# A change to a kernel

A Trainium2 kernel in Tile for eight cores. Each change is traced through the code before it is run; then its result is given, and at the end why.

## The inputs

From the reference program:

~~~python
D_MODEL = 1024
BATCH = 1
SEQ = 512
DEPTH = 1
GRID_W = 64
HEAD_DIM = 64
ATTN_HEADS = 8
ATTN_KV_HEADS = 2
ATTN_GROUP = ATTN_HEADS // ATTN_KV_HEADS
ROPE_THETA = 10000.0
Q_BLOCK = 128
HGRN_HEADS = 8
HGRN_KEY_DIM = 64
HGRN_VAL_DIM = 64
HGRN_CHUNK = 32
ATTN_WIDTH = ATTN_HEADS * HEAD_DIM
KV_WIDTH = ATTN_KV_HEADS * HEAD_DIM
HGRN_KW = HGRN_HEADS * HGRN_KEY_DIM
HGRN_VW = HGRN_HEADS * HGRN_VAL_DIM
D_FF = 2816
NORM_EPS = 1e-6
IN_SPLITS = (ATTN_WIDTH, KV_WIDTH, KV_WIDTH, HGRN_KW, HGRN_KW, HGRN_KW, HGRN_VW, HGRN_VW, D_MODEL, D_MODEL)
IN_WIDTH = 3 * KV_WIDTH + ATTN_WIDTH - KV_WIDTH + 3 * HGRN_KW + 2 * HGRN_VW + 2 * D_MODEL
kernel_name = "hybrid_gqa_axial_hgrn2_macaron"
_drawn_inputs = setup_float32
def setup_float32(seed: int = 0) -> dict:
    key = jax.random.key(0)
    ks = jax.random.split(key, 20)
    f32 = jnp.float32
    def w(k, shape, fan_in):
        return jax.random.normal(k, shape, f32) * (fan_in ** -0.5)
    def gain(k, shape):
        return 1.0 + 0.02 * jax.random.normal(k, shape, f32)
    return {
        "x": jax.random.normal(ks[0], (BATCH, SEQ, D_MODEL), f32),
        "ffn1_norm_g": gain(ks[1], (DEPTH, D_MODEL)),
        "ffn1_w_gate": w(ks[2], (DEPTH, D_MODEL, D_FF), D_MODEL),
        "ffn1_w_up": w(ks[3], (DEPTH, D_MODEL, D_FF), D_MODEL),
        "ffn1_w_down": w(ks[4], (DEPTH, D_FF, D_MODEL), D_FF),
        "mix_norm_g": gain(ks[5], (DEPTH, D_MODEL)),
        "w_in": w(ks[6], (DEPTH, D_MODEL, IN_WIDTH), D_MODEL),
        "q_norm_g": gain(ks[7], (DEPTH, HEAD_DIM)),
        "k_norm_g": gain(ks[8], (DEPTH, HEAD_DIM)),
        "hgrn_lb_logits": 0.1 * jax.random.normal(ks[9], (2, DEPTH + 1, HGRN_KW), f32),
        "hgrn_out_norm_g": gain(ks[10], (DEPTH, HGRN_VW)),
        "w_branch_attn": w(ks[11], (DEPTH, ATTN_WIDTH, D_MODEL), ATTN_WIDTH),
        "w_branch_hgrn": w(ks[12], (DEPTH, HGRN_VW, D_MODEL), HGRN_VW),
        "w_out": w(ks[13], (DEPTH, D_MODEL, D_MODEL), D_MODEL),
        "ffn2_norm_g": gain(ks[14], (DEPTH, D_MODEL)),
        "ffn2_w_gate": w(ks[15], (DEPTH, D_MODEL, D_FF), D_MODEL),
        "ffn2_w_up": w(ks[16], (DEPTH, D_MODEL, D_FF), D_MODEL),
        "ffn2_w_down": w(ks[17], (DEPTH, D_FF, D_MODEL), D_FF),
        "final_norm_g": gain(ks[18], (D_MODEL,)),
    }
def setup_float32(seed=0):
    import zlib
    import numpy as np
    out = dict(_drawn_inputs(seed))
    spreads = {}
    factors = {'ffn1_norm_g': 5.869,
     'mix_norm_g': 5.759,
     'q_norm_g': 8.0,
     'k_norm_g': 8.0,
     'hgrn_lb_logits': 8.0,
     'hgrn_out_norm_g': 8.0,
     'ffn2_norm_g': 7.548,
     'final_norm_g': 2.91}
    for name, (base, spread) in spreads.items():
        noise = np.random.default_rng([zlib.crc32(name.encode()), seed]).standard_normal(out[name].shape)
        drawn = base * np.exp(spread * noise) if base else spread * noise
        out[name] = __import__('jax').numpy.asarray(drawn.astype(out[name].dtype))
    for name, factor in factors.items():
        out[name] = (out[name] * factor).astype(out[name].dtype)
    return out
def setup_inputs():
    return {k: jnp.asarray(v).astype(jnp.bfloat16) for k, v in setup_float32(0).items()}
~~~

## The kernel

This version passes the check below. Parts that the changes do not touch are left out, as marked.

~~~python
import numpy as np
import ml_dtypes
import concourse.bass as bass
from concourse import mybir
from concourse.libnrt import PhysicalAddress, logical_to_physical_core_id, get_dma_mask_from_physical
BF = mybir.dt.bfloat16
F16 = mybir.dt.float16
F32 = mybir.dt.float32
AF = mybir.ActivationFunctionType
OP = mybir.AluOpType
AX = mybir.AxisListType
EPS = 1e-6
def input_shard_spec():
    w4 = ("core_b", "hbm")
    return {
        "x": (None, "core_a", None),
        "ffn1_w_gate": (None, None, w4), "ffn1_w_up": (None, None, w4), "ffn1_w_down": (None, w4, None),
        "ffn2_w_gate": (None, None, w4), "ffn2_w_up": (None, None, w4), "ffn2_w_down": (None, w4, None),
        "w_branch_attn": (None, None, "hbm"), "w_branch_hgrn": (None, None, "hbm"),
        "w_out": (None, "hbm", None),
        "hgrn_lb_logits": (None, None, "hbm"), "hgrn_out_norm_g": (None, "hbm"),
    }
def peer(arm, lg):
    base = arm.logical - arm.logical % 8
    ph = logical_to_physical_core_id(base + lg, arm.node_id_4)
    pa = PhysicalAddress.from_phys(ph, arm.node_id_4)
    return pa, get_dma_mask_from_physical(arm.pa.phys, ph)
def count(arm, lg):
    base = arm.logical - arm.logical % 8
    ph = logical_to_physical_core_id(base + lg, arm.node_id_4)
    return bin(get_dma_mask_from_physical(ph, arm.pa.phys)).count("1")
# ... lines 32 to 49 left out
def rope_consts():
    pos = np.arange(512, dtype=np.float32)
    inv = (np.float32(10000.0) ** (-np.arange(16, dtype=np.float32) / 16)).astype(np.float32)
    ang = np.concatenate([np.floor(pos / 64)[:, None] * inv, (pos % 64)[:, None] * inv], axis=1)
    return np.concatenate([np.cos(ang), np.sin(ang)], axis=1).astype(np.float32)
def kernel(tc, ins, outs):
    nc = tc.nc
    V, A, T, G, SP = nc.vector, nc.scalar, nc.tensor, nc.gpsimd, nc.sync
# ... lines 58 to 63 left out
    d_pair = nc.inline_tensor((np.tile(eye[:32, :32], (4, 4))).astype(np.float32), name="c_pair")
    d_rope = nc.inline_tensor(rope_consts(), name="c_rope")
    SYNC = mybir.DependencyInfo(mybir.DependencyClass.Sync, mybir.DependencyReason.DATA)
    with tc.sbuf_pool(name="w", bufs=1) as wp, tc.psum_pool(name="ps", bufs=5) as pp:
        def sb(shape, dt, name, tag=None):
            return wp.tile(shape, dt, name=name, tag=tag or name)
        def bank(name, dt=F32, hold=False):
            return pp.tile([128, 512] if dt == F32 else [128, 1024], dt, name=name, tag="hold" if hold else "bank", bufs=3 if hold else 5)
        gates = {}
        def load(out, in_, gate=None):
            d = SP.dma_start(out=out, in_=in_)
            if gate is not None:
                gates.setdefault(gate, []).append(d)
            return d
        def mark(gate, inst):
            for d in gates.pop(gate, ()):
                tc.add_manual_dep(d.ins, inst.ins.name, SYNC, reason="load window " + gate)
# ... lines 81 to 83 left out
        d1 = sb([128, 6, 1024], BF, "d1", tag="w2")
        ident = sb([128, 128], BF, "ident")
# ... lines 86 to 94 left out
        A.dma_start(out=ident[:], in_=d_id[:, :])
# ... lines 96 to 109 left out
        def wslice(o, w):
            for t_, o_, w_ in wsec.values():
                if o_ <= o < o_ + w_:
                    return t_[:, :, o - o_:o - o_ + w]
        wv = ins["w_in"][0].rearrange("(k p) n -> p k n", p=128)
        def load_in(dst, off, width, gate=None, part=None):
            lo, n = part or (0, width)
            load(wslice(dst, width)[:, :, lo:lo + n], wv[:, :, bass.ds(hh * width + off + lo, n)], gate)
# ... lines 118 to 137 left out
        hng = sb([128, 256], BF, "hng")
# ... lines 139 to 146 left out
        for t_, nm in ((wba, "w_branch_attn"), (wbh, "w_branch_hgrn")):
            load(t_[:, 0:2, :], ins[nm][0][bass.ds(hh * 256, 256), :].rearrange("(k p) n -> p k n", p=128), "g3")
            load(t_[:, 2:4, :], ins[nm][0][bass.ds((1 - hh) * 256, 256), :].rearrange("(k p) n -> p k n", p=128), "g3")
        wo = sb([128, 4, 1024], BF, "wo")
        wov = ins["w_out"][0].rearrange("(k p) n -> p k n", p=128)
        for k in range(0, 4, 2):
            load(wo[:, k:k + 2], wov[:, k:k + 2], "g3")
        g2v = ins["ffn2_w_gate"][0].rearrange("(k p) n -> p k n", p=128)
        u2v = ins["ffn2_w_up"][0].rearrange("(k p) n -> p k n", p=128)
        gu2 = sb([128, 2, 8, 704], BF, "gu2", tag="w0")
        for c in range(2):
            for i, v_ in enumerate((g2v, u2v)):
                load(gu2[:, i, :, 352 * c:352 * c + 352], v_[:, :, 352 * c:352 * c + 352], ("g3", "g4", "g5", "g6")[2 * c + i])
        d2 = sb([128, 6, 1024], BF, "d2", tag="w2")
        dd2 = ins["ffn2_w_down"][0]
        load(d2[:, 0:5, 0:512], dd2[0:640, 0:512].rearrange("(k p) n -> p k n", p=128), "g7")
        load(d2[0:64, 5, :], dd2[640:704, :], "g7")
        load(d2[:, 0:5, 512:1024], dd2[0:640, 512:1024].rearrange("(k p) n -> p k n", p=128), "g7")
        fng = sb([128, 256], BF, "fng")
        pairm = sb([128, 128], F32, "pairm")
        for c in range(4):
            load(fng[32 * c:32 * c + 32, :], ins["final_norm_g"][256 * c:256 * c + 256].partition_broadcast(32), "g7")
        load(pairm[:], d_pair[:, :], "g7")
        ra1 = [sb([128, 512], BF, f"ra1{n}") for n in range(2)]
        rb1 = [sb([128, 512], BF, f"rb1{n}") for n in range(2)]
# ... lines 172 to 175 left out
        r2 = [sb([128, 512], BF, f"r2{n}") for n in range(2)]
# ... lines 177 to 182 left out
        ones = sb([128, 128], F32, "ones")
        wu = sb([128, 512], BF, "wu")
        V.memset(wu[:], 0.0)
        G.memset(nhalf[:], -0.5)
        rc2 = sb([128, 3], F32, "rc2")
        re2 = sb([128, 3], F32, "re2")
        for i_, f_ in enumerate((1.0, 4.0)):
            G.memset(rc2[:, i_:i_ + 1], f_ / 1024)
            G.memset(re2[:, i_:i_ + 1], f_ * EPS)
        G.memset(ones[:], 1.0)
        G.memset(rs[:, :, :, :, 0:64], 0.0)
        G.memset(rs[:, :, :, :, 64:66], 1.0)
        G.memset(outb[0][:], 0.0)
        G.memset(outb[1][:], 0.0)
        def rstd_of(ss, n, scale, name, eng=None):
            o = sb([128, n], F32, name)
            (eng or G).tensor_scalar(out=o[:], in0=ss, scalar1=scale, scalar2=EPS, op0=OP.mult, op1=OP.add)
            G.tensor_tensor(out=o[:], in0=o[:], in1=nhalf[:, 0:n], op=OP.pow)
            return o
        with tc.collective(replica_groups=[list(range(8))],
                           shared_outs=[ra1[0][:], ra1[1][:], rb1[0][:], rb1[1][:], kv[:], rs[:], oa[:], oh[:], r2[0][:], r2[1][:], hxo[:], ryo[:], x2r[:], r3[0][:], r3[1][:], outb[0][:], outb[1][:]], sems=22) as cc, \
                tc.manual_schedule(engines={mybir.EngineType.PE, mybir.EngineType.Activation, mybir.EngineType.DVE, mybir.EngineType.Pool}):
            sem = cc.sems
            POOL = [mybir.EngineType.Pool]
            LAG, NLOC = 3, 5
# ... lines 208 to 210 left out
            def switch(lag=LAG):
                idx = len(sent)
                sent.append({})
                lo, done[0] = done[0], max(done[0], idx - lag + 1)
                for arm in tc.SwitchCoreId(POOL, n=128):
                    key = (arm.logical, arm.pa.phys)
                    for i_ in range(lo, idx - lag + 1):
                        drain(arm, key, i_)
                    yield (arm, idx, key)
            def drain(arm, key, i):
                if i >= 0 and sent[i].get(key):
                    n_, srcs = sent[i][key]
                    cc.wait_inc(local[i % NLOC], n_, acquire_for_writing=srcs, block_collective=True)
            def send(ctx, lg, dst, src, s):
                arm, idx, key = ctx
                pa, mask = peer(arm, lg)
                cc.remote_dma(dst, src, remote_sem=s, pid=pa.pnc, routing_id=pa.rid, dma_engine_mask=mask, local_sem=local[idx % NLOC])
                n_, srcs = sent[idx].get(key, (0, []))
                sent[idx][key] = (n_ + bin(mask).count("1"), srcs + [src])
            def warm(n, name, hold=True):
                b_ = bank(name, hold=hold)
                for _ in range(n):
                    T.matmul(b_[:], lhsT=wu[:, 0:128], rhs=wu[:], start=True, stop=True)
            blk = (V.partition_id() // 2) % 2
            warm(9, "wua")
            gp = bank("gp", BF)
            gains = sb([128, 24], F32, "gains")
            T.transpose(gp[:, 0:24], gain_r[:, :], ident[0:24, 0:24])
            A.activation(gains[:], gp[:, 0:24], AF.Copy)
            junk = sb([128, 1024], BF, "junk")
            junk2 = sb([128, 1024], BF, "junk2", tag="j2")
# ... lines 242 to 244 left out
            for j in range(2):
                for k in range(8):
                    o_ = 256 * (k % 4) + 128 * j
                    T.transpose(px[k // 4][:, o_:o_ + 128], xin[:, j, 128 * k:128 * k + 128], ident[:])
            for q_ in range(2):
                V.tensor_tensor(out=xT[:, 2 * q_:2 * q_ + 2].rearrange("p k j t -> p k (j t)"), in0=px[0][:, 512 * q_:512 * q_ + 512].rearrange("p (k t) -> p k t", k=2),
                                in1=gains[:, 2 * q_:2 * q_ + 2].unsqueeze(2).to_broadcast([128, 2, 256]), op=OP.mult)
            for k in range(4):
                A.activation(xT[:, 4 + k].rearrange("p j t -> p (j t)"), px[1][:, 256 * k:256 * k + 256], AF.Copy, scale=gains[:, 4 + k:5 + k])
            warm(3, "wub")
            A.activation(junk[:], xin[:, 0, :], AF.Square, accum_out=ss1[:, 0:1])
            V.scalar_tensor_tensor(out=junk2[:], in0=xin[:, 1, :], scalar=1.0, in1=xin[:, 1, :], op0=OP.mult, op1=OP.mult, accum_out=ss1[:, 1:2])
            rs1 = rstd_of(ss1[:], 2, 1.0 / 1024, "rs1")
            dg = sb([128, 2, 128], F32, "dg")
            for j in range(2):
                V.tensor_scalar(out=dg[:, j, :], in0=ident[:], scalar1=rs1[:, j:j + 1], scalar2=None, op0=OP.mult)
            R = sb([128, 256], F32, "R")
            hT = sb([128, 6, 256], BF, "hT", tag="b3")
            sg = sb([128, 6, 256], BF, "sg", tag="a3")
            gs = sb([128, 6, 256], F32, "gs", tag="g6")
            for c in range(3):
                blks = [(2 * c, 128), (2 * c + 1, 128 if c < 2 else 64)]
                bg = bank(f"bg{c}")
                bu = bank(f"bu{c}")
                parts = [(128, 2 * c, 2)] if c < 2 else [(128, 4, 1), (64, 5, 1)]
                vw = lambda b_, mw, m, nb_: b_[0:mw, 256 * (m - 2 * c):256 * (m - 2 * c) + 256 * nb_].rearrange("p (a t) -> p a t", a=nb_)
                rbc = lambda mw, nb_: R[0:mw, :].unsqueeze(1).to_broadcast([mw, nb_, 256])
                for w_, b_ in ((0, bg), (1, bu)):
                    for i, (m, mw) in enumerate(blks):
                        for k in range(8):
                            o_ = 128 * m
                            T.matmul(b_[0:mw, 256 * i:256 * i + 256], lhsT=gu1[:, w_, k, o_:o_ + mw], rhs=xT[:, k].rearrange("p j t -> p (j t)"),
                                     start=(k == 0), stop=(k == 7))
                    if c == 0 and w_ == 1:
# ... lines 279 to 300 left out
            p1 = sb([128, 2, 1024], BF, "p1", tag="a4")
            for j in range(2):
                for n in range(2):
                    c_ = slice(512 * n, 512 * n + 512)
                    bd = bank(f"bd{j}{n}", hold=True)
                    for m in range(6):
                        mw = 128 if m < 5 else 64
                        mm = T.matmul(bd[:], lhsT=hT[0:mw, m, 128 * j:128 * j + 128], rhs=d1[0:mw, m, 512 * n:512 * n + 512],
                                      start=(m == 0), stop=(j == 0 and m == 5))
                        if j == 1 and n == 0 and m == 0:
                            mark("g0", mm)
                    if j == 1:
                        T.matmul(bd[:], lhsT=ident[:], rhs=ra1[n][:], start=False, stop=True)
                    sc_ = 1.0 if j == 0 else 0.5
                    A.activation(p1[:, j, c_], bd[:], AF.Copy, scale=sc_)
                    for ctx in switch():
                        arm = ctx[0]
                        lg = arm.logical % 8
                        if j == 0:
                            send(ctx, lg ^ 2, ra1[n][:], p1[:, 0, c_], sem[0 if n == 0 else 13 + 6])
                            cc.wait_inc(sem[0 if n == 0 else 13 + 6], count(arm, lg ^ 2), acquire=[ra1[n][:]])
                        else:
                            send(ctx, lg ^ 1, rb1[n][:], p1[:, 1, c_], sem[1 if n == 0 else 12])
                            cc.wait_inc(sem[1 if n == 0 else 12], count(arm, lg ^ 1), acquire=[rb1[n][:]])
                if j == 0:
                    A.activation(lbt[:], lbd[:].rearrange("p a b -> p (a b)"), AF.Tanh, scale=0.5)
                    V.tensor_scalar(out=lbt[:], in0=lbt[:], scalar1=-0.25, scalar2=-0.25, op0=OP.mult, op1=OP.add)
            def col(s_, o, w):
                return s_[o // 512][:, o % 512:o % 512 + w] if isinstance(s_, list) else s_[:, o:o + w]
            def sum_exchange(srcs, gcol, name, gate=None, gate_at=0, halves=True):
                hx = sb([128, 8, 128], BF, name)
                bs = [bank(name + "a"), bank(name + "b")]
                bx = [bank(name + "c", hold=True), bank(name + "d", hold=True)]
                last = len(srcs) - 1
                for i, s_ in enumerate(srcs):
                    for q_ in range(2):
                        for k in range(4 * q_, 4 * q_ + 4):
                            mm = T.matmul(bs[q_][:, 128 * (k % 4):128 * (k % 4) + 128], lhsT=col(s_, 128 * k, 128), rhs=ident[:],
                                          start=(i == 0 and k % 4 == 0), stop=(i == last), skip_group_check=True)
                            if gate and i == gate_at and k == 0:
                                mark(gate, mm)
                        if i == last and q_ == 0 and halves:
                            T.matmul(bx[0][:], lhsT=ident[:], rhs=col(s_, 0, 512), start=False, stop=True, skip_group_check=True)
                    for q_ in range(2):
                        if not (i == last and q_ == 0 and halves):
                            T.matmul(bx[q_][:], lhsT=ident[:], rhs=col(s_, 512 * q_, 512), start=(i == 0), stop=(i == last), skip_group_check=True)
                for q_ in range(2):
                    V.tensor_tensor(out=hx[:, 4 * q_:4 * q_ + 4, :], in0=bs[q_][:].rearrange("p (k t) -> p k t", k=4),
                                    in1=gains[:, gcol + 4 * q_:gcol + 4 * q_ + 4].unsqueeze(2).to_broadcast([128, 4, 128]), op=OP.mult)
                ss = sb([128, 2], F32, name + "ss")
                for q_ in range(2):
                    A.activation(junk[:, 512 * q_:512 * q_ + 512], bx[q_][:], AF.Square, accum_out=ss[:, q_:q_ + 1])
                rr_ = sb([128, 2], F32, name + "r")
                V.scalar_tensor_tensor(out=rr_[:], in0=ss[:, 0:1].to_broadcast([128, 2]), scalar=ss[:, 1:2], in1=rc2[:, 0:2], op0=OP.add, op1=OP.mult)
                V.tensor_tensor(out=rr_[:], in0=rr_[:], in1=re2[:, 0:2], op=OP.add)
                G.tensor_tensor(out=rr_[:], in0=rr_[:], in1=nhalf[:, 0:2], op=OP.pow)
                xb = sb([128, 1024], BF, name + "x", tag="j2" if name == "hx2" else name + "x")
                return hx, rr_, xb, bx
            hx1, rx2, x1, bx1 = sum_exchange([xin[:, 1, :], p1[:, 1, :], rb1], 8, "hx1", "g1", 1)
            rx, rxh = rx2[:, 0:1], rx2[:, 1:2]
            def proj(o, w, b_, lo=0):
                for k in range(8):
                    mm = T.matmul(b_[:, lo:lo + w], lhsT=hx1[:, k, :], rhs=wslice(o, w)[:, k, :], start=(k == 0), stop=(k == 7))
                return mm
# ... lines 365 to 398 left out
            def rope(E_, lo, n, tb):
                a_ = akq[:, lo:lo + n, :]
                if tb == 0:
                    E_.tensor_tensor(out=ra[:, lo:lo + n, :], in0=a_, in1=ropeA[:, tb, :].unsqueeze(1).to_broadcast([128, n, 64]), op=OP.mult)
                for half in range(2):
                    E_.tensor_tensor(out=rb[:, lo:lo + n, 32 * half:32 * half + 32], in0=akq[:, lo:lo + n, 32 - 32 * half:64 - 32 * half],
                                     in1=ropeB[:, tb, 32 * half:32 * half + 32].unsqueeze(1).to_broadcast([128, n, 32]), op=OP.mult)
# ... lines 406 to 446 left out
            def kmm(d, p):
                bk = bank(f"bk{d}{p}")
                mm = T.matmul(bk[:], lhsT=lf[:, 256 * d + 128 * p:256 * d + 128 * p + 128], rhs=hcs[:, d, 0:512], start=True, stop=True)
                A.activation(eK[:, d, p, :], bk[:], AF.Exp)
                return mm
# ... lines 452 to 490 left out
            mx = sb([128, 4], F32, "mx")
# ... lines 492 to 495 left out
            P = sb([128, 4, 512], F16, "P", tag="a4")
            PT = sb([128, 4, 4, 128], F16, "PT", tag="b4")
            q12 = sb([128, 2, 2, 2, 128], BF, "q12", tag="q12x")
            kK = sb([128, 2, 2, 4, 128], BF, "kK", tag="g6")
            bg_ = bank("pg", hold=True)
            proj(1408, 256, bg_)
            eg = sb([128, 256], F32, "eg", tag="ehx")
            A.activation(eg[:], bg_[:, 0:256], AF.Exp, scale=nrx[:, 0:1])
            A.activation(eg[:], eg[:], AF.Ln, bias=1.0)
            A.activation(eg[:], eg[:], AF.Exp, scale=-1.0)
            def kq(d):
                for p in range(2):
                    V.tensor_tensor(out=kK[:, d, p], in0=eK[:, d, p, :].rearrange("q (n s) -> q n s", n=4),
                                    in1=qkT[:, 2 + 2 * d + p, :].unsqueeze(1).to_broadcast([128, 4, 128]), op=OP.mult)
                    (V if d == 0 else G).tensor_tensor(out=q12[:, d, p], in0=eQ[:, d, p, :].rearrange("q (a t) -> q a t", a=2),
                                    in1=qkT[:, p, :].unsqueeze(1).to_broadcast([128, 2, 128]), op=OP.mult)
            bsa = []
            def score(hd):
                e, p = hd % 2, hd // 2
                b_ = bank(f"sa{hd}")
                bsa.append(b_)
                T.matmul(b_[:], lhsT=qT[64 * e:64 * e + 64, p, :], rhs=kv[64 * e:64 * e + 64, :, 0:128], start=True, stop=True)
                V.tensor_reduce(out=mx[:, hd:hd + 1], in_=b_[:], axis=AX.X, op=OP.max)
            def nbexp(pr):
                V.scalar_tensor_tensor(out=nb[:, 2 * pr:2 * pr + 2], in0=mx[:, 2 * pr:2 * pr + 2], scalar=-1.0, in1=qsc[:, 2 * pr:2 * pr + 2], op0=OP.mult, op1=OP.mult)
                for hd in range(2 * pr, 2 * pr + 2):
                    A.activation(P[:, hd, :], bsa[hd][:], AF.Exp, scale=qsc[:, hd:hd + 1], bias=nb[:, hd:hd + 1], accum_out=sums[:, hd:hd + 1])
            st = sb([128, 2, 2, 64], F32, "st")
            S = sb([128, 2, 2, 64], BF, "S")
            def dec(i):
                return rs[:, i, :, :, 64:65].to_broadcast([128, 2, 2, 64])
            V.tensor_scalar(out=qsc[:], in0=rq[:], scalar1=0.125, scalar2=None, op0=OP.mult)
            kq(0)
            score(0)
            score(1)
            sc = [bank("sce"), bank("sco")]
            def smm(d):
                for p in range(2):
                    for n in range(4):
                        for e in range(2):
                            i = 2 * p + d
                            T.matmul(sc[e][:, 128 * i + 32 * n:128 * i + 32 * n + 32], lhsT=kK[64 * e:64 * e + 64, d, p, n, :],
                                     rhs=q12[64 * e:64 * e + 64, d, p, 0, 32 * n:32 * n + 32], start=True, stop=True)
            smm(0)
            nbexp(0)
            score(2)
            kq(1)
            G.tensor_tensor(out=st[:], in0=rs[:, 0, :, :, 0:64], in1=dec(1), op=OP.mult)
            G.tensor_tensor(out=st[:], in0=st[:], in1=rs[:, 1, :, :, 0:64], op=OP.add)
            G.tensor_tensor(out=st[:], in0=st[:], in1=dec(2), op=OP.mult)
            G.tensor_tensor(out=S[:], in0=st[:], in1=rs[:, 2, :, :, 0:64], op=OP.add)
            sgn = sb([128, 256], F32, "sgn", tag="sgx")
            V.scalar_tensor_tensor(out=sgn[:], in0=bg_[:, 0:256], scalar=rx, in1=eg[:], op0=OP.mult, op1=OP.mult)
            G.tensor_tensor(out=sgn[:], in0=sgn[:], in1=hng[:], op=OP.mult)
            bga = bank("pga", hold=True)
            proj(1664, 512, bga)
            score(3)
            smm(1)
            nbexp(1)
            sT = sb([128, 2, 2, 2, 128], BF, "sT", tag="thx")
            def mask(e):
                V.scalar_tensor_tensor(out=sT[:, e].rearrange("q p d t -> q p (d t)"), in0=sc[e][:].rearrange("q (p x) -> q p x", p=2), scalar=1e30,
                                       in1=msk[:].rearrange("q d t -> q (d t)").unsqueeze(1).to_broadcast([128, 2, 256]), op0=OP.min, op1=OP.mult)
            def pt(pr):
                bt = bank(f"bt{pr}", F16)
                for i in range(8):
                    hd, j = 2 * pr + i // 4, i % 4
                    T.transpose(bt[:, 128 * i:128 * i + 128], P[:, hd, 128 * j:128 * j + 128], ident16[:])
                return bt
            mask(0)
            mask(1)
            bgb = bank("pgb", hold=True)
            def gbh(lo):
                for k in range(lo, lo + 4):
                    T.matmul(bgb[:], lhsT=hx1[:, k, :], rhs=wslice(2176, 512)[:, k, :], start=(k == 0), stop=(k == 7))
            gbh(0)
            bt0 = pt(0)
            V.tensor_copy(PT[:, 0:2].rearrange("q a b c -> q (a b c)"), bt0[:])
            bh = [bank("bhe"), bank("bho")]
            for e in range(2):
                for p in range(2):
                    hd = 2 * p + e
                    o_ = bh[e][:, 64 * p:64 * p + 64]
                    for d in range(2):
                        T.matmul(o_, lhsT=sT[:, e, p, d, :], rhs=hi[:, 64 * hd:64 * hd + 64], start=(d == 0 and p == 0), stop=False, skip_group_check=True)
            for p in range(2):
                for e in range(2):
                    for d in range(2):
                        mm = T.matmul(bh[e][:, 64 * p:64 * p + 64], lhsT=q12[64 * e:64 * e + 64, d, p, 1, :], rhs=S[64 * e:64 * e + 64, d, p, :],
                                      start=False, stop=(d == 1), skip_group_check=True)
            so = sb([128, 2, 2, 64], F32, "so")
            sso = sb([128, 4], F32, "sso")
            of = sb([128, 2, 2, 64], F32, "of", tag="ehx")
            bhv = [bh[e][:, 0:128].rearrange("q (p x) -> q p x", p=2) for e in range(2)]
            for e in range(2):
                A.activation(so[:, :, e, :], bhv[e], AF.Square)
            V.tensor_reduce(out=sso[:], in_=so[:].rearrange("q a b c -> q (a b) c"), axis=AX.X, op=OP.add)
            ro = rstd_of(sso[:], 4, 1.0 / 64, "ro", V)
            for e in range(2):
                V.tensor_tensor(out=of[:, :, e, :], in0=bhv[e], in1=sgn[:].rearrange("q (p e x) -> q p e x", p=2, e=2)[:, :, e, :], op=OP.mult)
            bt1 = pt(1)
            gbh(4)
            A.activation(PT[:, 2:3].rearrange("q a b c -> q (a b c)"), bt1[:, 0:512], AF.Copy)
            A.preload_act_table_set("silu_and_others")
            V.tensor_copy(PT[:, 3:4].rearrange("q a b c -> q (a b c)"), bt1[:, 512:1024])
            V.reciprocal(rsum[:], sums[:])
            bo = bank("bo")
            for hd in range(4):
                for j in range(4):
                    T.matmul(bo[:, 64 * hd:64 * hd + 64], lhsT=PT[:, hd, j, :], rhs=kv[:, j, 128:192], start=(j == 0), stop=(j == 3))
            warm(2, "wuc")
            og = sb([128, 256], BF, "og")
            V.tensor_tensor(out=og[:].rearrange("q (a b) -> q a b", a=4), in0=of[:].rearrange("q a b c -> q (a b) c"), in1=ro[:].unsqueeze(2).to_broadcast([128, 4, 64]), op=OP.mult)
            ob = sb([128, 4, 64], BF, "ob")
            V.tensor_tensor(out=ob[:], in0=bo[:, 0:256].rearrange("q (a b) -> q a b", a=4), in1=rsum[:].unsqueeze(2).to_broadcast([128, 4, 64]), op=OP.mult)
            ph = bank("pho", BF)
            for p in range(2):
                T.transpose(ph[:, 128 * p:128 * p + 128], og[:, 128 * p:128 * p + 128], ident[:])
            V.tensor_copy(oh[:, 0:2, :].rearrange("q a b -> q (a b)"), ph[:, 0:256])
            for ctx in switch():
# ... lines 616 to 620 left out
            for p in range(2):
                T.transpose(po[:, 128 * p:128 * p + 128], ob[:, 2 * p:2 * p + 2, :].rearrange("q a b -> q (a b)"), ident[:])
            V.tensor_copy(oa[:, 0:2, :].rearrange("q a b -> q (a b)"), po[:, 0:256])
            for ctx in switch():
                arm = ctx[0]
                lg = arm.logical % 8
                send(ctx, lg ^ 1, oa[:, 2:4, :], oa[:, 0:2, :], sem[4])
                cc.wait_inc(sem[4], count(arm, lg ^ 1), acquire=[oa[:, 2:4, :]])
            tga = sb([128, 512], BF, "tga")
            A.activation(tga[:], bga[:], AF.Tanh, scale=rxh)
            tgb = sb([128, 512], BF, "tgb")
            A.activation(tgb[:], bgb[:], AF.Tanh, scale=rxh)
            warm(4, "wud")
            ya = bank("ya")
            yh = bank("yh")
            for b_, o_, w_ in ((yh, oh, wbh), (ya, oa, wba)):
                for k in range(4):
                    mm = T.matmul(b_[:], lhsT=o_[:, k, :], rhs=w_[:, k, :], start=(k == 0), stop=(k == 3))
                    if k == 0 and b_ is yh:
                        mark("g4", mm)
            m1 = sb([128, 512], BF, "m1", tag="ex")
            m2 = sb([128, 512], BF, "m2", tag="kx")
            V.scalar_tensor_tensor(out=m2[:], in0=tgb[:], scalar=1.0, in1=yh[:], op0=OP.add, op1=OP.mult)
            for q_ in range(2):
                V.scalar_tensor_tensor(out=m1[:, 256 * q_:256 * q_ + 256], in0=tga[:, 256 * q_:256 * q_ + 256], scalar=1.0, in1=ya[:, 256 * q_:256 * q_ + 256], op0=OP.add, op1=OP.mult)
            pm = [bank("pma"), bank("pmb")]
            mT = sb([128, 4, 128], BF, "mT")
            for q_ in range(2):
                for k in range(2 * q_, 2 * q_ + 2):
                    for i, m_ in enumerate((m2, m1)):
                        T.matmul(pm[q_][:, 128 * (k % 2):128 * (k % 2) + 128], lhsT=m_[:, 128 * k:128 * k + 128], rhs=ident[:],
                                 start=(i == 0), stop=(i == 1))
                A.activation(mT[:, 2 * q_:2 * q_ + 2].rearrange("q a b -> q (a b)"), pm[q_][:, 0:256], AF.Copy, scale=0.5)
            p2 = sb([128, 1024], BF, "p2", tag="q12x")
            for n in range(2):
                bw = bank(f"bw{n}")
                for k in range(4):
                    mm = T.matmul(bw[:], lhsT=mT[:, k, :], rhs=wo[:, k, 512 * n:512 * n + 512], start=(k == 0), stop=(k == 3))
                A.activation(p2[:, 512 * n:512 * n + 512], bw[:], AF.Copy)
                for ctx in switch():
                    arm = ctx[0]
                    lg = arm.logical % 8
                    send(ctx, lg ^ 1, r2[n][:], p2[:, 512 * n:512 * n + 512], sem[6 + 5 * n])
                    cc.wait_inc(sem[6 + 5 * n], count(arm, lg ^ 1), acquire=[r2[n][:]])
            mark("g5", mm)
            hx2, ry2, x2, bx2 = sum_exchange([x1, p2, r2], 16, "hx2", "g6", 2)
            ry = ry2[:, 0:1]
            for ctx in switch():
                arm = ctx[0]
                lg = arm.logical % 8
                send(ctx, lg ^ 2, hxo[:], hx2[:], sem[7])
                cc.wait_inc(sem[7], count(arm, lg ^ 2), acquire=[hxo[:]])
            for q_ in range(2):
                V.tensor_copy(x2[:, 512 * q_:512 * q_ + 512], bx2[q_][:])
            ry8 = sb([128, 8], F32, "ry8")
            V.tensor_copy(ry8[:], ry.to_broadcast([128, 8]))
            for ctx in switch():
# ... lines 678 to 682 left out
                for t_ in (2 * h, 2 * h + 1):
                    for q_ in range(4):
                        send(ctx, (lg & 4) | t_, x2r[32 * q_:32 * q_ + 32, b, :], x2[32 * t_:32 * t_ + 32, 256 * q_:256 * q_ + 256], sem[10])
                cc.wait_inc(sem[8], count(arm, lg ^ 2), acquire=[ryo[:]])
                cc.wait_inc(sem[10], sum(4 * count(arm, (lg & 4) | (2 * b_) | ((lg & 3) >> 1)) for b_ in range(2)), acquire=[x2r[:]])
            s2 = sb([128, 2, 704], BF, "s2", tag="a3")
            h2 = sb([128, 2, 704], BF, "h2", tag="hcsx")
            h2T = [sb([128, 2, 4, 128], BF, "h2Ta", tag="b3"), sb([128, 2, 2, 128], BF, "h2Tb")]
            def gu(j, o, w, mid=None):
                hx, r_ = ((hxo, ryo[:, 0:1]), (hx2, ry))[j]
                bb_ = [bank(f"bg2{j}{o}"), bank(f"bu2{j}{o}")]
                for i in range(2):
                    for k in range(8):
                        mm = T.matmul(bb_[i][:, 0:w], lhsT=hx[:, k, :], rhs=gu2[:, i, k, o:o + w], start=(k == 0), stop=(k == 7))
                    if i == 0:
                        A.activation(s2[:, j, o:o + w], bb_[0][:, 0:w], AF.Silu, scale=r_)
                        if mid:
                            mid()
                V.scalar_tensor_tensor(out=h2[:, j, o:o + w], in0=bb_[1][:, 0:w], scalar=r_, in1=s2[:, j, o:o + w], op0=OP.mult, op1=OP.mult)
                return mm
            def tr(j, lo):
                bt2 = bank(f"bt2{j}{lo}", BF)
                slot = bass.ds(blk if j == 1 else 1 - blk, 1)
                if lo == 0:
                    for m in range(4):
                        T.transpose(bt2[:, 128 * m:128 * m + 128], h2[:, j, 128 * m:128 * m + 128], ident[:])
                    V.tensor_copy(h2T[0][:, slot, :, :].rearrange("q o a b -> q (o a b)"), bt2[:, 0:512])
                else:
                    T.transpose(bt2[:, 0:128], h2[:, j, 512:640], ident[:])
                    T.transpose(bt2[0:64, 128:256], h2[:, j, 640:704], ident[:])
                    V.tensor_copy(h2T[1][:, slot, 0, :].rearrange("q o b -> q (o b)"), bt2[:, 0:128])
                    V.tensor_copy(h2T[1][0:64, slot, 1, :].rearrange("q o b -> q (o b)"), bt2[0:64, 128:256])
            p3 = sb([128, 2, 1024], BF, "p3", tag="a4")
            fin = [None, None]
            rz = [None, None]
            y = [sb([128, 256], BF, f"y{i}") for i in range(2)]
            def down(j, n, after=None):
                bd2 = bank(f"bd2{j}{n}", hold=True)
                for m in range(6):
                    mw = 128 if m < 5 else 64
                    l_ = h2T[0][:, j, m, :] if m < 4 else h2T[1][0:mw, j, m - 4, :]
                    T.matmul(bd2[:], lhsT=l_, rhs=d2[0:mw, m, 512 * n:512 * n + 512], start=(m == 0), stop=(m == 5))
                    if after and m == 2:
                        after()
                A.activation(p3[:, j, 512 * n:512 * n + 512], bd2[:], AF.Copy, scale=0.5)
                for ctx in switch():
                    arm = ctx[0]
                    lg = arm.logical % 8
                    for t_ in range(4):
                        for q_ in (2 * n, 2 * n + 1):
                            send(ctx, (lg & 4) | t_, r3[j][32 * q_:32 * q_ + 32, lg & 3, :],
                                 p3[32 * t_:32 * t_ + 32, j, 256 * q_:256 * q_ + 256], sem[(9, 20)[j]])
                    if n == 1:
                        cc.wait_inc(sem[(9, 20)[j]], sum(4 * count(arm, (lg & 4) | t_) for t_ in range(4)), acquire=[r3[j][:]])
            def fin_a(j):
                fin[j] = bank(f"fin{j}")
                T.matmul(fin[j][:, 0:256], lhsT=ident[:], rhs=x2r[:, j, :], start=True, stop=False)
                for t_ in range(4):
                    T.matmul(fin[j][:, 0:256], lhsT=ident[:], rhs=r3[j][:, t_, :], start=False, stop=(t_ == 3))
            def fin_b(j):
                ssf = sb([128, 1], F32, f"ssf{j}")
                A.activation(junk[:, 0:256], fin[j][:, 0:256], AF.Square, accum_out=ssf[:])
                pss = bank(f"pss{j}")
                T.matmul(pss[:, 0:1], lhsT=pairm[:], rhs=ssf[:], start=True, stop=True)
                rz_ = rstd_of(pss[:, 0:1], 1, 1.0 / 1024, f"rz{j}", V)
                V.scalar_tensor_tensor(out=y[j][:], in0=fin[j][:, 0:256], scalar=rz_[:, 0:1], in1=fng[:], op0=OP.mult, op1=OP.mult)
                for ctx in switch():
                    arm = ctx[0]
                    lg = arm.logical % 8
                    t_ = lg & 3
                    for q_ in range(4):
# ... lines 754 to 756 left out
            ov = outs[0][0].rearrange("(a j p) c -> j a p c", a=2, j=2)
            mm = gu(1, 0, 352)
            mark("g7", mm)
            gu(1, 352, 352)
            gu(0, 0, 512, mid=lambda: tr(1, 0))
            tr(1, 4)
            gu(0, 512, 192, mid=lambda: tr(0, 0))
            tr(0, 4)
            down(0, 0)
            down(0, 1)
            down(1, 0)
            down(1, 1, after=lambda: fin_a(0))
            fin_b(0)
            for a_ in range(2):
# ... lines 771 to 776 left out
            for a_ in range(2):
                (SP if a_ == 0 else A).dma_start(out=ov[1, a_], in_=outb[1][:, a_, :])
~~~

## The check

Each version is built for the chip and then run in the instruction-level simulator with its race detector on. The run must end, and the outputs must be finite and agree with the reference within bounds. A version can fail by a data race, a semaphore race, a deadlock, NaN or inf, wrong values, a read of memory that it has not written, or a refusal by the build. The simulator fills memory that was never written with NaN and refuses most reads of bytes that still belong to an earlier tile. Tile gives a tile its slot at its first write; tiles of one tag take their slots in the order in which the code first writes them, while other ready work may be reordered; a deadlock over slots is found when the kernel is built.

## Change 1, to the kernel above

~~~diff
--- before.py
+++ after.py
@@ -156,7 +156,7 @@
         gu2 = sb([128, 2, 8, 704], BF, "gu2", tag="w0")
         for c in range(2):
             for i, v_ in enumerate((g2v, u2v)):
-                load(gu2[:, i, :, 352 * c:352 * c + 352], v_[:, :, 352 * c:352 * c + 352], ("g3", "g4", "g5", "g6")[2 * c + i])
+                load(gu2[:, i, :, 352 * c:352 * c + 352], v_[:, :, 352 * c:352 * c + 352], ("g4", "g4", "g5", "g5")[2 * c + i])
         d2 = sb([128, 6, 1024], BF, "d2", tag="w2")
         dd2 = ins["ffn2_w_down"][0]
         load(d2[:, 0:5, 0:512], dd2[0:640, 0:512].rearrange("(k p) n -> p k n", p=128), "g7")
@@ -190,6 +190,9 @@
             G.memset(rc2[:, i_:i_ + 1], f_ / 1024)
             G.memset(re2[:, i_:i_ + 1], f_ * EPS)
         G.memset(ones[:], 1.0)
+        epsb = sb([128, 1], F32, "epsb")
+        G.memset(epsb[:], EPS)
+        V.memset(d1[64:128, 5, :], 0.0)
         G.memset(rs[:, :, :, :, 0:64], 0.0)
         G.memset(rs[:, :, :, :, 64:66], 1.0)
         G.memset(outb[0][:], 0.0)
@@ -198,6 +201,11 @@
             o = sb([128, n], F32, name)
             (eng or G).tensor_scalar(out=o[:], in0=ss, scalar1=scale, scalar2=EPS, op0=OP.mult, op1=OP.add)
             G.tensor_tensor(out=o[:], in0=o[:], in1=nhalf[:, 0:n], op=OP.pow)
+            return o
+        def lrstd(ss, n, scale, name):
+            o = sb([128, n], F32, name)
+            A.activation(o[:], ss, AF.Ln, scale=scale, bias=epsb[:, 0:1])
+            A.activation(o[:], o[:], AF.Exp, scale=-0.5)
             return o
         with tc.collective(replica_groups=[list(range(8))],
                            shared_outs=[ra1[0][:], ra1[1][:], rb1[0][:], rb1[1][:], kv[:], rs[:], oa[:], oh[:], r2[0][:], r2[1][:], hxo[:], ryo[:], x2r[:], r3[0][:], r3[1][:], outb[0][:], outb[1][:]], sems=22) as cc, \
@@ -229,8 +237,7 @@
                 sent[idx][key] = (n_ + bin(mask).count("1"), srcs + [src])
             def warm(n, name, hold=True):
                 b_ = bank(name, hold=hold)
-                for _ in range(n):
-                    T.matmul(b_[:], lhsT=wu[:, 0:128], rhs=wu[:], start=True, stop=True)
+                return [T.matmul(b_[:], lhsT=wu[:, 0:128], rhs=wu[:], start=True, stop=True) for _ in range(n)][0]
             blk = (V.partition_id() // 2) % 2
             warm(9, "wua")
             gp = bank("gp", BF)
@@ -260,6 +267,7 @@
                 V.tensor_scalar(out=dg[:, j, :], in0=ident[:], scalar1=rs1[:, j:j + 1], scalar2=None, op0=OP.mult)
             R = sb([128, 256], F32, "R")
             hT = sb([128, 6, 256], BF, "hT", tag="b3")
+            V.memset(hT[64:128, 5, :], 0.0)
             sg = sb([128, 6, 256], BF, "sg", tag="a3")
             gs = sb([128, 6, 256], F32, "gs", tag="g6")
             for c in range(3):
@@ -304,8 +312,7 @@
                     c_ = slice(512 * n, 512 * n + 512)
                     bd = bank(f"bd{j}{n}", hold=True)
                     for m in range(6):
-                        mw = 128 if m < 5 else 64
-                        mm = T.matmul(bd[:], lhsT=hT[0:mw, m, 128 * j:128 * j + 128], rhs=d1[0:mw, m, 512 * n:512 * n + 512],
+                        mm = T.matmul(bd[:], lhsT=hT[:, m, 128 * j:128 * j + 128], rhs=d1[:, m, 512 * n:512 * n + 512],
                                       start=(m == 0), stop=(j == 0 and m == 5))
                         if j == 1 and n == 0 and m == 0:
                             mark("g0", mm)
@@ -510,11 +517,12 @@
                     (V if d == 0 else G).tensor_tensor(out=q12[:, d, p], in0=eQ[:, d, p, :].rearrange("q (a t) -> q a t", a=2),
                                     in1=qkT[:, p, :].unsqueeze(1).to_broadcast([128, 2, 128]), op=OP.mult)
             bsa = []
-            def score(hd):
+            def score(hd, hold=False):
                 e, p = hd % 2, hd // 2
-                b_ = bank(f"sa{hd}")
+                b_ = bank(f"sa{hd}", hold=hold)
                 bsa.append(b_)
                 T.matmul(b_[:], lhsT=qT[64 * e:64 * e + 64, p, :], rhs=kv[64 * e:64 * e + 64, :, 0:128], start=True, stop=True)
+            def maxof(hd):
                 V.tensor_reduce(out=mx[:, hd:hd + 1], in_=b_[:], axis=AX.X, op=OP.max)
             def nbexp(pr):
                 V.scalar_tensor_tensor(out=nb[:, 2 * pr:2 * pr + 2], in0=mx[:, 2 * pr:2 * pr + 2], scalar=-1.0, in1=qsc[:, 2 * pr:2 * pr + 2], op0=OP.mult, op1=OP.mult)
@@ -537,21 +545,25 @@
                             T.matmul(sc[e][:, 128 * i + 32 * n:128 * i + 32 * n + 32], lhsT=kK[64 * e:64 * e + 64, d, p, n, :],
                                      rhs=q12[64 * e:64 * e + 64, d, p, 0, 32 * n:32 * n + 32], start=True, stop=True)
             smm(0)
+            score(2)
+            score(3, True)
+            maxof(0)
+            maxof(1)
             nbexp(0)
-            score(2)
+            sgn = sb([128, 256], F32, "sgn", tag="sgx")
+            V.scalar_tensor_tensor(out=sgn[:], in0=bg_[:, 0:256], scalar=rx, in1=eg[:], op0=OP.mult, op1=OP.mult)
+            G.tensor_tensor(out=sgn[:], in0=sgn[:], in1=hng[:], op=OP.mult)
             kq(1)
             G.tensor_tensor(out=st[:], in0=rs[:, 0, :, :, 0:64], in1=dec(1), op=OP.mult)
             G.tensor_tensor(out=st[:], in0=st[:], in1=rs[:, 1, :, :, 0:64], op=OP.add)
             G.tensor_tensor(out=st[:], in0=st[:], in1=dec(2), op=OP.mult)
             G.tensor_tensor(out=S[:], in0=st[:], in1=rs[:, 2, :, :, 0:64], op=OP.add)
-            sgn = sb([128, 256], F32, "sgn", tag="sgx")
-            V.scalar_tensor_tensor(out=sgn[:], in0=bg_[:, 0:256], scalar=rx, in1=eg[:], op0=OP.mult, op1=OP.mult)
-            G.tensor_tensor(out=sgn[:], in0=sgn[:], in1=hng[:], op=OP.mult)
+            smm(1)
+            maxof(2)
+            maxof(3)
+            nbexp(1)
             bga = bank("pga", hold=True)
             proj(1664, 512, bga)
-            score(3)
-            smm(1)
-            nbexp(1)
             sT = sb([128, 2, 2, 2, 128], BF, "sT", tag="thx")
             def mask(e):
                 V.scalar_tensor_tensor(out=sT[:, e].rearrange("q p d t -> q p (d t)"), in0=sc[e][:].rearrange("q (p x) -> q p x", p=2), scalar=1e30,
@@ -583,21 +595,21 @@
                     for d in range(2):
                         mm = T.matmul(bh[e][:, 64 * p:64 * p + 64], lhsT=q12[64 * e:64 * e + 64, d, p, 1, :], rhs=S[64 * e:64 * e + 64, d, p, :],
                                       start=False, stop=(d == 1), skip_group_check=True)
+            bt1 = pt(1)
+            gbh(4)
+            A.activation(PT[:, 2:3].rearrange("q a b c -> q (a b c)"), bt1[:, 0:512], AF.Copy)
+            V.tensor_copy(PT[:, 3:4].rearrange("q a b c -> q (a b c)"), bt1[:, 512:1024])
             so = sb([128, 2, 2, 64], F32, "so")
             sso = sb([128, 4], F32, "sso")
             of = sb([128, 2, 2, 64], F32, "of", tag="ehx")
             bhv = [bh[e][:, 0:128].rearrange("q (p x) -> q p x", p=2) for e in range(2)]
             for e in range(2):
-                A.activation(so[:, :, e, :], bhv[e], AF.Square)
-            V.tensor_reduce(out=sso[:], in_=so[:].rearrange("q a b c -> q (a b) c"), axis=AX.X, op=OP.add)
-            ro = rstd_of(sso[:], 4, 1.0 / 64, "ro", V)
+                for p in range(2):
+                    A.activation(so[:, p, e, :], bhv[e][:, p, :], AF.Square, accum_out=sso[:, 2 * p + e:2 * p + e + 1])
+            ro = lrstd(sso[:], 4, 1.0 / 64, "ro")
             for e in range(2):
                 V.tensor_tensor(out=of[:, :, e, :], in0=bhv[e], in1=sgn[:].rearrange("q (p e x) -> q p e x", p=2, e=2)[:, :, e, :], op=OP.mult)
-            bt1 = pt(1)
-            gbh(4)
-            A.activation(PT[:, 2:3].rearrange("q a b c -> q (a b c)"), bt1[:, 0:512], AF.Copy)
             A.preload_act_table_set("silu_and_others")
-            V.tensor_copy(PT[:, 3:4].rearrange("q a b c -> q (a b c)"), bt1[:, 512:1024])
             V.reciprocal(rsum[:], sums[:])
             bo = bank("bo")
             for hd in range(4):
@@ -627,17 +639,15 @@
                 send(ctx, lg ^ 1, oa[:, 2:4, :], oa[:, 0:2, :], sem[4])
                 cc.wait_inc(sem[4], count(arm, lg ^ 1), acquire=[oa[:, 2:4, :]])
             tga = sb([128, 512], BF, "tga")
-            A.activation(tga[:], bga[:], AF.Tanh, scale=rxh)
             tgb = sb([128, 512], BF, "tgb")
             A.activation(tgb[:], bgb[:], AF.Tanh, scale=rxh)
-            warm(4, "wud")
+            A.activation(tga[:], bga[:], AF.Tanh, scale=rxh)
+            mark("g4", warm(4, "wud"))
             ya = bank("ya")
             yh = bank("yh")
             for b_, o_, w_ in ((yh, oh, wbh), (ya, oa, wba)):
                 for k in range(4):
                     mm = T.matmul(b_[:], lhsT=o_[:, k, :], rhs=w_[:, k, :], start=(k == 0), stop=(k == 3))
-                    if k == 0 and b_ is yh:
-                        mark("g4", mm)
             m1 = sb([128, 512], BF, "m1", tag="ex")
             m2 = sb([128, 512], BF, "m2", tag="kx")
             V.scalar_tensor_tensor(out=m2[:], in0=tgb[:], scalar=1.0, in1=yh[:], op0=OP.add, op1=OP.mult)
@@ -662,8 +672,7 @@
                     lg = arm.logical % 8
                     send(ctx, lg ^ 1, r2[n][:], p2[:, 512 * n:512 * n + 512], sem[6 + 5 * n])
                     cc.wait_inc(sem[6 + 5 * n], count(arm, lg ^ 1), acquire=[r2[n][:]])
-            mark("g5", mm)
-            hx2, ry2, x2, bx2 = sum_exchange([x1, p2, r2], 16, "hx2", "g6", 2)
+            hx2, ry2, x2, bx2 = sum_exchange([x1, p2, r2], 16, "hx2", "g5", 1)
             ry = ry2[:, 0:1]
             for ctx in switch():
                 arm = ctx[0]
@@ -686,7 +695,9 @@
                 cc.wait_inc(sem[8], count(arm, lg ^ 2), acquire=[ryo[:]])
                 cc.wait_inc(sem[10], sum(4 * count(arm, (lg & 4) | (2 * b_) | ((lg & 3) >> 1)) for b_ in range(2)), acquire=[x2r[:]])
             s2 = sb([128, 2, 704], BF, "s2", tag="a3")
-            h2 = sb([128, 2, 704], BF, "h2", tag="hcsx")
+            h2 = sb([128, 2, 768], BF, "h2", tag="hcsx")
+            G.memset(h2[:, :, 704:768], 0.0)
+            G.memset(d2[64:128, 5, :], 0.0)
             h2T = [sb([128, 2, 4, 128], BF, "h2Ta", tag="b3"), sb([128, 2, 2, 128], BF, "h2Tb")]
             def gu(j, o, w, mid=None):
                 hx, r_ = ((hxo, ryo[:, 0:1]), (hx2, ry))[j]
@@ -708,10 +719,9 @@
                         T.transpose(bt2[:, 128 * m:128 * m + 128], h2[:, j, 128 * m:128 * m + 128], ident[:])
                     V.tensor_copy(h2T[0][:, slot, :, :].rearrange("q o a b -> q (o a b)"), bt2[:, 0:512])
                 else:
-                    T.transpose(bt2[:, 0:128], h2[:, j, 512:640], ident[:])
-                    T.transpose(bt2[0:64, 128:256], h2[:, j, 640:704], ident[:])
-                    V.tensor_copy(h2T[1][:, slot, 0, :].rearrange("q o b -> q (o b)"), bt2[:, 0:128])
-                    V.tensor_copy(h2T[1][0:64, slot, 1, :].rearrange("q o b -> q (o b)"), bt2[0:64, 128:256])
+                    for m in range(2):
+                        T.transpose(bt2[:, 128 * m:128 * m + 128], h2[:, j, 512 + 128 * m:640 + 128 * m], ident[:])
+                    V.tensor_copy(h2T[1][:, slot, :, :].rearrange("q o a b -> q (o a b)"), bt2[:, 0:256])
             p3 = sb([128, 2, 1024], BF, "p3", tag="a4")
             fin = [None, None]
             rz = [None, None]
@@ -719,9 +729,8 @@
             def down(j, n, after=None):
                 bd2 = bank(f"bd2{j}{n}", hold=True)
                 for m in range(6):
-                    mw = 128 if m < 5 else 64
-                    l_ = h2T[0][:, j, m, :] if m < 4 else h2T[1][0:mw, j, m - 4, :]
-                    T.matmul(bd2[:], lhsT=l_, rhs=d2[0:mw, m, 512 * n:512 * n + 512], start=(m == 0), stop=(m == 5))
+                    l_ = h2T[0][:, j, m, :] if m < 4 else h2T[1][:, j, m - 4, :]
+                    T.matmul(bd2[:], lhsT=l_, rhs=d2[:, m, 512 * n:512 * n + 512], start=(m == 0), stop=(m == 5))
                     if after and m == 2:
                         after()
                 A.activation(p3[:, j, 512 * n:512 * n + 512], bd2[:], AF.Copy, scale=0.5)
@@ -744,7 +753,7 @@
                 A.activation(junk[:, 0:256], fin[j][:, 0:256], AF.Square, accum_out=ssf[:])
                 pss = bank(f"pss{j}")
                 T.matmul(pss[:, 0:1], lhsT=pairm[:], rhs=ssf[:], start=True, stop=True)
-                rz_ = rstd_of(pss[:, 0:1], 1, 1.0 / 1024, f"rz{j}", V)
+                rz_ = lrstd(pss[:, 0:1], 1, 1.0 / 1024, f"rz{j}")
                 V.scalar_tensor_tensor(out=y[j][:], in0=fin[j][:, 0:256], scalar=rz_[:, 0:1], in1=fng[:], op0=OP.mult, op1=OP.mult)
                 for ctx in switch():
                     arm = ctx[0]
@@ -761,6 +770,7 @@
             gu(0, 0, 512, mid=lambda: tr(1, 0))
             tr(1, 4)
             gu(0, 512, 192, mid=lambda: tr(0, 0))
+            A.preload_act_table_set("natural_log_exp_and_others")
             tr(0, 4)
             down(0, 0)
             down(0, 1)
~~~

### Trace

1. The hunks, in order.
 - gu2 loads: gates become g4, g4, g5, g5; g3 and g6 lose theirs.
 - New `epsb` [128,1]; V memset of d1[64:128,5,:] (tag w2).
 - New `lrstd`: Ln then Exp on ScalarE.
 - `warm` returns its first matmul.
 - V memset of hT[64:128,5,:] (tag b3).
 - First down projection contracts 128 rows for m=5.
 - `score` gains `hold`; the reduce moves into `maxof(hd)`.
 - Scores 2 and 3 move ahead of the maxima; sgn, smm(1) and nbexp(1) move; sa3 goes to tag hold.
 - pt(1), gbh(4) and the PT copies move ahead of the norm; sso comes from accum_out; ro from `lrstd`.
 - tgb before tga; mark g4 moves to warm("wud").
 - mark g5 goes inside `sum_exchange`, gate_at 1.
 - h2 widens to 768; memsets of its pad and of d2[64:128,5,:].
 - `tr` and `down` use full 128 rows; rz from `lrstd`; one table preload is added.

2. Gates. Order g4: the two c=0 loads carry g4, popped at `mark("g4", warm(4, "wud"))`. The c=1 loads carry g5, popped at i=1, k=0 of the second `sum_exchange`. Both marks precede `gu(1, 0, 352)`, which reads gu2. No load carries g6 now, and no printed line marks it. `gates.pop(gate, ())` takes an empty gate anyway. `warm` returns element [0], and n is 9, 3, 2 or 4, so the list is never empty. This closes.

3. Padding of the first down projection. Matmul m=5 now reads hT[64:128,5,:] and d1[64:128,5,:]. Both are zeroed by V under those names, hT ahead of its readers and d1 outside the collective. The original loads of d1 (left out) matched a 64-row read. Memsets cover all 256 columns of hT and all 1024 of d1, and start at partition 64 in both operands. Zero times zero adds nothing. Closes on the two memset lines.

4. Padding of the second. `G.memset(h2[:, :, 704:768], 0.0)` covers the upper 64 of the columns that `512 + 128 * m : 640 + 128 * m` takes for m=1 (640:768). Transposed, they fill bt2[64:128,128:256] with zeros, so the copy of bt2[:, 0:256] reads only written bytes. d2[64:128,5,:] is zeroed by GpSimd while the load fills d2[0:64,5,:]: disjoint partitions. Both are SBUF, so GpSimd is legal. Row 5 of d2 is read in full in `down`, whose operands are both written. Closes.

5. `lrstd`. Ln(scale·ss + eps), then Exp at -0.5, gives (scale·ss+eps)^-0.5. epsb is written by `G.memset(epsb[:], EPS)`. ScalarE may read pss in PSUM. sso columns 2p+e for p, e in 0..1 are 0, 1, 2, 3, so all four are written, and the order agrees with ro's use on `(a b)`. The Trainium skill says one set holds both exp and ln, and that the table loads are normally placed for each activation that needs one. Closes.

6. Hold slots. The hold tag has three. Live: pg, then sa3, then pga. pg is last read by the sgn product, sa3 by nbexp(1); pgb is first written after both. Is there a cycle? sgn reads only pg, eg and rx, and nothing that V issues ahead of it needs pgb, so pg frees independently of pgb. Closes.

7. `maxof`. Its body is `V.tensor_reduce(out=mx[:, hd:hd + 1], in_=b_[:], axis=AX.X, op=OP.max)`. Which b_ is this? The function takes only hd and assigns no b_. In `score`, `b_ = bank(f"sa{hd}", hold=hold)` is local to `score`, and so unseen here. The list `bsa` is not indexed. So b_ resolves to the enclosing scope, kernel.

8. Does kernel bind b_ at all? Yes: `for w_, b_ in ((0, bg), (1, bu)):` inside `for c in range(3)` is a plain statement there, so there is no NameError. First trip: bg0, bu0; last: c=2 leaves b_ = bu2. The lambda `vw` and the b_ in `warm`, `proj` and the generator are local. The later binding, `for b_, o_, w_ in ((yh, oh, wbh), ...)`, runs after all four maxof calls. Lines 365 to 398, 406 to 446 and 452 to 490 are left out and might rebind it; on the printed lines b_ is bu2. No rebinding at kernel level before score could make it sa0 to sa3, since these are first created in `score`.

9. What of bu2 is written? At c=2, blks is [(4, 128), (5, 64)]. For i=0: `b_[0:128, 0:256]`. For i=1: `b_[0:64, 256:512]`. The quarter [64:128, 256:512] receives no matmul; the Trainium skill says a PSUM write leaves inactive partitions' data untouched. maxof reads `b_[:]`, 128×512. Partitions 64 to 127 therefore read 256 columns that bu2 never wrote, left by an earlier tile of the slot or never written. The simulator refuses that.

10. Could slots deadlock before the run? With bu2 read by maxof(3), it keeps one of five bank slots. sa0, sa1, sce, sco fill the other four, and sa2's write in score(2) must wait. nbexp(0) frees sa0 and sa1; it needs maxof(0) and maxof(1), which need bu2 and not sa2. So the wait is met: V and A go on while PE stands at score(2). That part holds no cycle. Whether four slots suffice in the hidden middle is not shown; the printed users there take one or two (hx1a and hx1b, bk).

11. Should the read be allowed in some way, the maxima would still be unrelated to the scores. Gains of 8 on q and k give scores spread over tens to hundreds after qsc, so the Exp with a wrong bias into F16 P can overflow, giving inf and then NaN. That lies behind the refused read.

12. Forecast. The fault in `maxof` is certain on every schedule: b_ is not the score bank. Its first consequence, on the printed lines, is the read of bu2's unwritten quarter at maxof(0). A slot deadlock at the build is the second possibility, overflow the third. The other hunks closed.

Verdict before the run: it reads memory that it has not written, or goes out of bounds (chance of passing: 3 in 100).

### Result

The version read memory that it had not written, or went out of bounds.

~~~text
concourse.bass_interp.WorkerFailure: Worker process crashed during simulation: 1 (exit code 1), 2 (exit code 1), 3 (exit code 1), 4 (exit code 1), 5 (exit code 1), 6 (exit code 1), 7 (exit code 1), 8 (exit code 1)
Worker 1 raised RuntimeError: Attempt to read data for psum tensor bu2_362 (id: 12) accessed memory that's potentially conflicting with
- bg0_282 (line 71, id: 6)
(The other workers' errors are in this exception's `raised`, and on stderr.)
~~~

## Trying a fix

Steps 7 to 9 found it: b_ in maxof is the loop's last bank. The message names that tile, bu2_362 (id: 12), and the earlier owner of its unwritten bytes, bg0_282 (line 71, id: 6). The reduce must read its own score bank, bsa[hd].

~~~diff
--- before.py
+++ after.py
@@ -524,5 +524,5 @@
                 T.matmul(b_[:], lhsT=qT[64 * e:64 * e + 64, p, :], rhs=kv[64 * e:64 * e + 64, :, 0:128], start=True, stop=True)
             def maxof(hd):
-                V.tensor_reduce(out=mx[:, hd:hd + 1], in_=b_[:], axis=AX.X, op=OP.max)
+                V.tensor_reduce(out=mx[:, hd:hd + 1], in_=bsa[hd][:], axis=AX.X, op=OP.max)
             def nbexp(pr):
                 V.scalar_tensor_tensor(out=nb[:, 2 * pr:2 * pr + 2], in0=mx[:, 2 * pr:2 * pr + 2], scalar=-1.0, in1=qsc[:, 2 * pr:2 * pr + 2], op0=OP.mult, op1=OP.mult)
~~~

Scores 0 to 3 are appended to bsa in order before any maxof, and each matmul fills its whole bank. Now sa0, sa1, sce, sco and sa2 take all five bank slots, with sa3 in hold; nbexp(0) frees two before bt0 asks for one. Left-out lines might still tie the moved sgn or sa3 to a later reader, and the later padding and lrstd hunks have not run yet. These risks look small. Chance of passing: 85 in 100.

The patched version passed the check.

The pass confirms that the maxima now come from the score banks, and that the moved `sgn`, the held `sa3` and the five bank slots close with the left-out lines, which the forecast only guessed at. The padding and `lrstd` hunks passed together; none was tested alone, and the patched version was not run on a chip. The patch cures the fault, adds no ordering beyond the reads of the scores and gives up nothing of the change.

## Why change 1 failed

The deciding rules are Python scoping, from the code, and the refusal of bytes that belong to an earlier tile, from the check. Before the change the reduce stood inside `score`, where `b_` was the bank that the matmul above it had just filled.

On a chip the stale bytes would be read without complaint, and every softmax bias would rest on one wrong bank's maximum, the same for each head before `qsc`; how far outputs would move is not run.

The trace in hindsight. The forecast was right, and steps 7 to 9 decided it. The message settles the doubt of step 8 about left-out lines: `b_` in `kernel` was still `bu2` at the calls. It also settles step 10 for the failing version, since the build produced a program and no slot deadlock came first; the pass settles it for the patched version, though the step leaned on hidden lines.

Step 11's overflow to inf was a guess about values and stays not run; the patched version takes its maxima from the scores, so it lacks that fault.

To carry over. When a statement moves out of a nested function into a new one, resolve each name it uses in the new scope: a name whose local was left behind may silently resolve to an enclosing variable, here a loop variable that still held an old, partly written tile.
